# A change to a kernel

A Trainium2 kernel in Tile. Each change is traced through the code before it is run; then its result is given, and at the end why.

## The inputs

From the reference program:

~~~python
D_MODEL = 1024
BATCH = 1
SEQ = 512
DEPTH = 1
SB_HEADS = 8
SB_HEAD_DIM = 64
SB_WIDTH = SB_HEADS * SB_HEAD_DIM
SB_BLOCK = 128
POOL_WINDOWS = (2, 4, 8, 16)
POOL_GROUPS = 4
POOL_GROUP_DIM = 64
POOL_WIDTH = POOL_GROUPS * POOL_GROUP_DIM
GM_GROUPS = 4
GM_GROUP_DIM = 64
GM_WIDTH = GM_GROUPS * GM_GROUP_DIM
GM_CHUNK = 128
N_BRANCH = 3
D_FF = 4 * D_MODEL
RMS_EPS = 1e-6
IN_SIZES = (SB_WIDTH, SB_WIDTH, SB_WIDTH, POOL_WIDTH, GM_WIDTH, GM_WIDTH, N_BRANCH * D_MODEL)
D_IN = sum(IN_SIZES)
IN_SPLITS = tuple(int(s) for s in np.cumsum(IN_SIZES)[:-1])
kernel_name = "hybrid_stickbreak_pool_gmlp_block"
_drawn_inputs = setup_inputs
def setup_inputs(seed: int = 0) -> dict:
    key = jax.random.key(seed)
    ks = jax.random.split(key, 18)
    def nrm(k, shape, scale):
        return jax.random.normal(k, shape, jnp.float32) * scale
    def gain(k, shape):
        return 1.0 + 0.05 * jax.random.normal(k, shape, jnp.float32)
    return {
        "x": nrm(ks[0], (BATCH, SEQ, D_MODEL), 1.0),
        "w_in": nrm(ks[1], (DEPTH, D_MODEL, D_IN), D_MODEL ** -0.5),
        "w_pool": nrm(ks[2], (DEPTH, POOL_GROUPS, POOL_GROUP_DIM, POOL_GROUP_DIM), POOL_GROUP_DIM ** -0.5),
        "pool_scale": gain(ks[3], (DEPTH, POOL_WIDTH)),
        "gm_gain": gain(ks[4], (DEPTH, GM_WIDTH)),
        "w_spatial": nrm(ks[5], (DEPTH, GM_GROUPS, GM_CHUNK, GM_CHUNK), GM_CHUNK ** -0.5),
        "b_spatial": gain(ks[6], (DEPTH, GM_GROUPS, GM_CHUNK)),
        "w_br_sb": nrm(ks[7], (DEPTH, SB_WIDTH, D_MODEL), SB_WIDTH ** -0.5),
        "w_br_pool": nrm(ks[8], (DEPTH, POOL_WIDTH, D_MODEL), POOL_WIDTH ** -0.5),
        "w_br_gm": nrm(ks[9], (DEPTH, GM_WIDTH, D_MODEL), GM_WIDTH ** -0.5),
        "w_out": nrm(ks[10], (DEPTH, D_MODEL, D_MODEL), D_MODEL ** -0.5),
        "g_mix_pre": gain(ks[11], (DEPTH, D_MODEL)),
        "g_mix_post": gain(ks[12], (DEPTH, D_MODEL)),
        "g_ff_pre": gain(ks[13], (DEPTH, D_MODEL)),
        "g_ff_post": gain(ks[14], (DEPTH, D_MODEL)),
        "w_ff_in": nrm(ks[15], (DEPTH, D_MODEL, D_FF), D_MODEL ** -0.5),
        "w_ff_out": nrm(ks[16], (DEPTH, D_FF, D_MODEL), D_FF ** -0.5),
    }
def setup_inputs(seed=0):
    import zlib
    import numpy as np
    out = dict(_drawn_inputs(seed))
    spreads = {}
    factors = {'gm_gain': 4.758, 'b_spatial': 3.078}
    for name, (base, spread) in spreads.items():
        noise = np.random.default_rng([zlib.crc32(name.encode()), seed]).standard_normal(out[name].shape)
        drawn = base * np.exp(spread * noise) if base else spread * noise
        out[name] = __import__('jax').numpy.asarray(drawn.astype(out[name].dtype))
    for name, factor in factors.items():
        out[name] = (out[name] * factor).astype(out[name].dtype)
    return out
~~~

## The kernel

This version passes the check below.

~~~python
from contextlib import ExitStack
from itertools import chain
import concourse.bass as bass
import concourse.tile as tile
from concourse import mybir
from concourse._compat import with_exitstack
from concourse.masks import make_identity
F32 = mybir.dt.float32
F32R = mybir.dt.float32r
BF16 = mybir.dt.bfloat16
I32 = mybir.dt.int32
AF = mybir.ActivationFunctionType
ALU = mybir.AluOpType
PSUM = bass.MemoryType.PSUM
P = 128
T = 512
D = 1024
NT = T // P
KD = D // P
HEADS = 8
DH = 64
FF = 4096
EPS = 1e-6
GELU_C = 0.044715
GELU_S = 1.5957691216057308
C_Q, C_K, C_V, C_P, C_U, C_GV, C_G = 0, 512, 1024, 1536, 1792, 2048, 2304
CHUNK = 1024
AHEAD = 3
NO_SYNC = mybir.DependencyInfo(mybir.DependencyClass.NoSync, mybir.DependencyReason.DATA)
RAW, HL = 3, 6
FILLS = (2, 1, 3, 5)
LEAD = 36
WARM = 6
V_ORDER = """sq00 sq01 rms0 scale00 splitvp scale01 turn00 sq10 sq11 rms1 cols00 hh00 turn01 rest00
             scale10 splitvp cols01 scale11 mm01 turn10 splitvp cols10 mm02 sq20 sq21 rms2 turn11
             cols11 mm10 mm11 scale20 scale21 splitvp mm12 turn20 turn21 cols20 cols21 sq30 sq31
             rms3 mm03 scale30 scale31 mm13 mm20 mm21 turn30 turn31 cols30 cols31 splitv mm22 mm23
             mm30 splitv mm31 mm32 mm33"""
LOADS = (0, "w", 1, "w", "w", 2, 3)
@with_exitstack
def trunk_layer(ctx: ExitStack, tc: tile.TileContext, x, w_in, w_pool, pool_scale, gm_gain,
                w_spatial, b_spatial, w_br_sb, w_br_pool, w_br_gm, w_out, g_mix_pre,
                g_mix_post, g_ff_pre, g_ff_post, w_ff_in, w_ff_out, out):
    nc = tc.nc
    x2 = x[0]
    o2 = out[0]
    cst = ctx.enter_context(tc.tile_pool(name="cst", bufs=1))
    wp = ctx.enter_context(tc.tile_pool(name="wp", bufs=1))
    sb = ctx.enter_context(tc.tile_pool(name="sb", bufs=1))
    sm = ctx.enter_context(tc.tile_pool(name="sm", bufs=4))
    RINGS = {"main": 18, "out": 16, "tmp": 12, "nb": 2, "be": 2}
    def slot(ring, name, dt=F32):
        return sb.tile([P, T], dt, name=name, tag=ring, bufs=RINGS[ring])
    class InOrder:
        def __init__(self, engine, on):
            self.engine, self.on, self.last, self.floor = engine, on, None, None
        def __getattr__(self, name):
            op = getattr(self.engine, name)
            def issue(*args, **kw):
                i = op(*args, **kw).ins
                before = self.last if self.on else self.floor
                if before is not None:
                    tc.add_manual_dep(i, before.name, NO_SYNC, reason="order of the program")
                self.last = i
            return issue
    pe, act, dve, sp = (InOrder(e, True) for e in (nc.tensor, nc.scalar, nc.vector, nc.sync))
    def wide(name, dt=F32R):
        return sb.tile([P, 2 * T], dt, name=name, tag="wide", bufs=2)
    w_in_k = w_in[0].rearrange("(k p) n -> p k n", p=P)
    w_out_k = w_out[0].rearrange("(k p) n -> p k n", p=P)
    ff_in_k = w_ff_in[0].rearrange("(k p) n -> p k n", p=P)
    ff_out_k = w_ff_out[0].rearrange("(k p) n -> p k n", p=P)
    br_sb_k = w_br_sb[0].rearrange("(k p) n -> p k n", p=P)
    br_pool_k = w_br_pool[0].rearrange("(k p) n -> p k n", p=P)
    br_gm_k = w_br_gm[0].rearrange("(k p) n -> p k n", p=P)
    plan = []
    def plan_cols(w, c0, n=256):
        first = len(plan)
        for k in range(0, w.shape[1], CHUNK // n):
            plan.append([w[:, k:k + CHUNK // n, c0:c0 + n]])
        return range(first, len(plan))
    use = {}
    use["v"] = plan_cols(w_in_k, C_V, 512)
    def plan_qk(hp):
        for n, w0 in (("q", C_Q), ("k", C_K)):
            plan.append([w_in_k[:, :, w0 + hp * P:w0 + hp * P + P]])
            use[n, hp] = range(len(plan) - 1, len(plan))
    plan_qk(0)
    use["u"] = plan_cols(w_in_k, C_U)
    use["gv"] = plan_cols(w_in_k, C_GV)
    plan_qk(1)
    use["p"] = plan_cols(w_in_k, C_P)
    plan_qk(2)
    PARTS = 3
    def plan_part(dd, then_qk=False):
        for b in (1, 2):
            use["g", b, dd] = plan_cols(w_in_k, C_G + b * D + dd * 256)
        if then_qk:
            plan_qk(3)
        use["br", dd] = range(len(plan), len(plan) + 1)
        plan.append([br_pool_k[:, :, dd * 256:dd * 256 + 256],
                     br_gm_k[:, :, dd * 256:dd * 256 + 256]])
    for dd in range(PARTS):
        plan_part(dd, dd == 0)
    for dd in range(KD // 2):
        if dd >= PARTS:
            plan_part(dd)
        use["g", 0, dd] = plan_cols(w_in_k, C_G + dd * 256)
        use["sb", dd] = range(len(plan), len(plan) + 1)
        plan.append([br_sb_k[:, :, dd * 256:dd * 256 + 256]])
    for hf in range(2):
        use["wo", hf] = plan_cols(w_out_k, hf * 512, 512)
    NB = 4
    FT = FF // P // NB
    for b in range(NB):
        for f in range(0, FT, 2):
            use["f1", b, f] = plan_cols(ff_in_k, (b * FT + f) * P)
        for hf in range(2):
            use["f2", b, hf] = plan_cols(ff_out_k[:, b * FT:(b + 1) * FT, :], hf * 512, 512)
    loaded, made = [], []
    def load_chunk():
        raw = wp.tile([P, CHUNK], F32, name="raw", bufs=RAW)
        at = 0
        for v in plan[len(loaded)]:
            _, a, b = v.shape
            sp.dma_start(raw[:, at:at + a * b].rearrange("p (a b) -> p a b", a=a), v)
            at += a * b
        loaded.append(raw)
    def split_chunk(engines="v"):
        raw = loaded[len(made)]
        hi = wp.tile([P, CHUNK], F32R, name="whi", bufs=HL)
        lo = wp.tile([P, CHUNK], F32R, name="wlo", bufs=HL)
        for n, e in enumerate(engines):
            c = slice(n * CHUNK // len(engines), (n + 1) * CHUNK // len(engines))
            act.copy(hi[:, c], raw[:, c])
            (nc.gpsimd if e == "p" else dve).tensor_sub(lo[:, c], raw[:, c], hi[:, c].bitcast(F32))
        at = 0
        outs = []
        for v in plan[len(made)]:
            _, a, b = v.shape
            outs.append(tuple(t[:, at:at + a * b].rearrange("p (a b) -> p a b", a=a)
                              for t in (hi, lo)))
            at += a * b
        made.append(outs)
        if len(loaded) < len(plan):
            load_chunk()
    class Weights:
        def __init__(self, key, part=0, keep=True, ahead=AHEAD):
            self.chunks, self.part, self.keep, self.ahead = use[key], part, keep, ahead
            self.tiles = [(i, k) for i in self.chunks
                          for k in range(plan[i][part].shape[1])]
        def __len__(self):
            return len(self.tiles)
        def __getitem__(self, k):
            i, j = self.tiles[k]
            live = self.chunks.start if self.keep else i
            while len(made) < min(len(plan), i + 1 + self.ahead, live + HL):
                split_chunk()
            h, l = made[i][self.part]
            return h[:, j, :], l[:, j, :]
    def split(src, hi, lo, scale=None):
        if scale is None:
            act.copy(hi, src)
            dve.tensor_sub(lo, src, hi.bitcast(F32))
        else:
            act.activation(hi, src, AF.Copy, scale=scale)
            dve.scalar_tensor_tensor(lo, src, scale, hi.bitcast(F32), ALU.mult,
                                           ALU.subtract)
    def mm3(ps, left, right, first, last):
        (lh, ll), (rh, rl) = left, right
        pe.matmul(ps, lhsT=lh, rhs=rh, start=first, stop=False)
        pe.matmul(ps, lhsT=lh, rhs=rl, start=False, stop=False)
        pe.matmul(ps, lhsT=ll, rhs=rh, start=False, stop=last)
    def cut(pair, s):
        return pair[0][:, s], pair[1][:, s]
    def rstd(parts, n, name):
        v = sm.tile([P, 1], F32, name=name + "v")
        dve.tensor_scalar(v, parts[0], 1.0 / n, EPS, ALU.mult, ALU.add)
        for part in parts[1:]:
            w = sm.tile([P, 1], F32, name=name + "v")
            dve.scalar_tensor_tensor(w, part, 1.0 / n, v, ALU.mult, ALU.add)
            v = w
        r = sm.tile([P, 1], F32, name=name + "r")
        nc.gpsimd.tensor_tensor(r, v, mhalf, ALU.pow)
        return r
    def rstd_d(ssq, name):
        return rstd([ssq[:, n:n + 1] for n in range(ssq.shape[1])], D, name)
    def square_sum(src, acc):
        act.activation(slot("tmp", "junk")[:, :src.shape[1]], src, AF.Square, accum_out=acc)
    def rms(xt):
        two = sm.tile([P, 2], F32, name="n2")
        for g in range(2):
            square_sum(xt[g], two[:, g:g + 1])
        return rstd_d(two, "n")
    def scaled(xt, r, gain, g):
        hn = slot("tmp", "hn")
        dve.scalar_tensor_tensor(hn, xt[g], r, gain[g], ALU.mult, ALU.mult)
        return hn
    def transposed(hn, bank):
        pt = bank.rearrange("p (j t) -> p j t", j=4)
        for j in range(4):
            pe.transpose(pt[:, j, :], hn[:, j * P:(j + 1) * P], ident)
        return pt
    def split_to(hT, pt, t, g):
        ks, ts_ = slice(4 * g, 4 * g + 4), slice(t * P, (t + 1) * P)
        split(pt, hT[0][:, ks, ts_], hT[1][:, ks, ts_])
    def load_x(t, ring):
        xt = [slot(ring, "xt") for _ in range(2)]
        for g in range(2):
            sp.dma_start(xt[g], x2[t * P:(t + 1) * P, g * T:(g + 1) * T])
        return xt
    def bcast_row(src, tiles):
        for g, t in enumerate(tiles):
            n = t.shape[1]
            sp.dma_start(
                t, src[g * n:(g + 1) * n].rearrange("(o n) -> o n", o=1).broadcast_to([P, n]))
        return tiles
    psum = ctx.enter_context(tc.tile_pool(name="psum", bufs=1, space=PSUM))
    def bank(tag, name, dt=F32):
        return psum.tile([P, T], dt, name=name, tag=tag,
                         bufs={"mm": 3, "z": 2, "tr": 2, "av": 1}[tag])
    grow = wide("grow", F32)
    dve.memset(grow[:, :T], 0.0)
    nc.gpsimd.memset(grow[:, T:], 0.0)
    act.dma_start(grow[:1, :], g_mix_pre)
    xts = {}
    for what in LOADS:
        if what == "w":
            load_chunk()
        else:
            xts[what] = load_x(what, "out")
    warm = wide("warm", F32).bitcast(BF16)[:, :T]
    dve.memset(warm, 0.0)
    ones = slot("be", "ones")[:, :P]
    dve.memset(ones, 1.0)
    wps = bank("av", "warm")
    for _ in range(WARM):
        pe.matmul(wps, lhsT=warm[:, :P], rhs=warm, start=True, stop=True)
    gpre = [bank("tr", "gpre") for _ in range(2)]
    for g in range(2):
        pe.matmul(gpre[g], lhsT=ones, rhs=grow[:, g * T:(g + 1) * T], start=True, stop=True)
    ident = cst.tile([P, P], F32, name="ident")
    make_identity(nc, ident)
    mhalf = cst.tile([P, 1], F32, name="mhalf")
    nc.gpsimd.memset(mhalf, -0.5)
    zeros = cst.tile([P, 1], F32, name="zeros")
    nc.gpsimd.memset(zeros, 0.0)
    act.activation(sm.tile([P, 1], F32, name="table"), zeros, AF.Sigmoid)
    def act_pair():
        return tuple(sb.tile([P, KD, T], F32R, name=f"hT{n}", tag=f"hT{n}", bufs=1)
                     for n in range(2))
    if True:
        hT = act_pair()
        def h_at(k, ts_=slice(0, T)):
            return hT[0][:, k, ts_], hT[1][:, k, ts_]
        wv = Weights("v", ahead=0)
        vT = [None] * NT
        psv = [None] * NT
        def v_part(t, c, which):
            if which == 0 and c == 0:
                psv[t] = bank("mm", "psv")
            ks, ts_ = range(2 * c, 2 * c + 2), slice(t * P, (t + 1) * P)
            if which == 0:
                for k in ks:
                    pe.matmul(psv[t], lhsT=h_at(k, ts_)[0], rhs=wv[k][0], start=k == 0, stop=False)
                return
            for k in ks:
                pe.matmul(psv[t], lhsT=h_at(k, ts_)[1], rhs=wv[k][0], start=False, stop=False)
            for k in ks:
                pe.matmul(psv[t], lhsT=h_at(k, ts_)[0], rhs=wv[k][1], start=False,
                          stop=k == KD - 1)
            if c == len(use["v"]) - 1:
                vT[t] = [slot("main", "v", F32R).rearrange("p (h a d) -> p h a d", h=4, a=2)
                         for _ in range(2)]
                for g in range(2):
                    split(psv[t][:, g * 256:(g + 1) * 256].rearrange("p (h d) -> p h d", h=4),
                          vT[t][g][:, :, 0, :], vT[t][g][:, :, 1, :])
        two, rs, hns, pts = {}, {}, {}, {}
        for step in V_ORDER.split():
            what = step.rstrip("0123")
            t, g = ([int(c) for c in step[len(what):]] + [0, 0])[:2]
            if what == "sq":
                if g == 0:
                    two[t] = sm.tile([P, 2], F32, name="n2")
                square_sum(xts[t][g], two[t][:, g:g + 1])
            elif what == "rms":
                rs[t] = rstd_d(two[t], "n")
            elif what == "scale":
                hns[t, g] = scaled(xts[t], rs[t], gpre, g)
            elif what == "turn":
                pts[t, g] = transposed(hns[t, g], bank("z", "trx"))
            elif what == "cols":
                split_to(hT, pts[t, g], t, g)
            elif what.startswith("split"):
                split_chunk(what[len("split"):])
            else:
                for which in {"hh": (0,), "rest": (1,), "mm": (0, 1)}[what]:
                    v_part(t, g, which)
        act.on = dve.on = sp.on = False
        sp.floor = sp.last
        def proj(wk, c):
            ps = bank("mm", "psc")
            for k in range(KD):
                mm3(ps, cut(wk[k], slice(c, c + P)), h_at(k), k == 0, k == KD - 1)
                yield
            return ps
        oT = [None] * 4
        qk = [None] * 4
        HALF = (slice(0, DH), slice(DH, P))
        def qk_pair(hp):
            up, dn = HALF
            ps = yield from proj(Weights(("q", hp)), 0)
            xq = [slot("main", "xq", F32R) for _ in range(2)]
            ql = slot("tmp", "ql", F32R)
            act.copy(xq[0], ps)
            dve.tensor_sub(ql, ps, xq[0].bitcast(F32))
            act.copy(xq[1][dn, :], ps[dn, :])
            act.copy(xq[0][dn, :], ql[up, :])
            act.copy(xq[1][up, :], ql[dn, :])
            ps = yield from proj(Weights(("k", hp)), 0)
            kh = [slot("main", "kh", F32R) for _ in range(2)]
            kl = slot("main", "kl", F32R)
            act.copy(kh[0], ps)
            dve.tensor_sub(kl, ps, kh[0].bitcast(F32))
            act.copy(kh[1][up, :], ps[dn, :])
            act.copy(kh[1][dn, :], ps[dn, :])
            act.copy(kh[0][dn, :], ps[up, :])
            qk[hp] = xq, kh, kl
        def stick_scores(hp, i):
            xq, kh, kl = qk[hp]
            n = (i + 1) * P
            tsl = slice(i * P, n)
            zs = [bank("z", "z") for _ in range(2)]
            for j in range(2):
                pe.matmul(zs[j][:, :n], lhsT=xq[j][:, tsl], rhs=kh[j][:, :n], start=True,
                                 stop=False)
            for j in range(2):
                pe.matmul(zs[j][:, :n], lhsT=xq[j][HALF[j], tsl], rhs=kl[HALF[j], :n],
                                 start=False, stop=True)
            res = []
            for j in range(2):
                nb, be = slot("nb", "nb"), slot("be", "be")
                act.activation(nb[:, :n], zs[j][:, :n], AF.Sigmoid, scale=-0.125)
                act.activation(be[:, :n], zs[j][:, :n], AF.Sigmoid, scale=0.125)
                for tile_, fill in ((nb, 1.0), (be, 0.0)):
                    nc.gpsimd.affine_select(tile_[:, n - P:n], tile_[:, n - P:n], [[-1, P]],
                                            ALU.is_ge, fill, base=-1, channel_multiplier=1)
                dve.tensor_tensor_scan(nb[:, :n][:, ::-1], nb[:, :n][:, ::-1],
                                             zeros.broadcast_to([P, n]), 1.0, ALU.mult, ALU.add)
                dve.tensor_mul(be[:, :n - 1], be[:, :n - 1], nb[:, 1:n])
                res.append(be)
            return res
        def stick_transpose(i, be):
            pt = bank("tr", "pt").rearrange("p (s t) -> p s t", s=NT)
            for s in range(i + 1):
                pe.transpose(pt[:, s, :], be[:, s * P:(s + 1) * P], ident)
            a = wide("a").rearrange("p (s a t) -> p s a t", s=NT, a=2)[:, :i + 1]
            split(pt[:, :i + 1, :], a[:, :, 0, :], a[:, :, 1, :])
            return a
        def stick_values(hp, i, parts, of):
            av = bank("av", "av").rearrange("p (j a t) -> p j a t", j=2, a=2)
            for j in range(2):
                hd = 2 * hp + j
                for s in range(i + 1):
                    vv = vT[s][hd // 4][:, hd % 4, :, :].rearrange("p a d -> p (a d)")
                    pe.matmul(av[:, j, :, :], lhsT=vv, rhs=parts[j][:, s, :, :],
                                     start=s == 0, stop=s == i)
            low = slot("tmp", "low")[:DH, :2 * P].rearrange("p (j t) -> p j t", j=2)
            act.copy(low, av[DH:P, :, 0, :])
            dve.tensor_add(low, av[0:DH, :, 0, :], low)
            for j in range(2):
                dve.tensor_add(of[HALF[j], i * P:(i + 1) * P], av[0:DH, j, 1, :],
                                     low[:, j, :])
        def attention(fill):
            units = [(hp, i) for hp in range(4) for i in range(NT)]
            be = parts = of = None
            for u in range(len(units) + 1):
                if u:
                    hp0, i0 = units[u - 1]
                    parts = []
                    for j in range(2):
                        parts.append(stick_transpose(i0, be[j]))
                        fill(FILLS[j])
                if u < len(units):
                    hp, i = units[u]
                    while qk[hp] is None:
                        fill(1)
                    be = stick_scores(hp, i)
                fill(FILLS[2])
                if u:
                    if i0 == 0:
                        of = slot("tmp", "of")
                    stick_values(hp0, i0, parts, of)
                    if i0 == NT - 1:
                        oT[hp0] = slot("out", "oh", F32R), slot("out", "ol", F32R)
                        split(of, *oT[hp0])
                fill(FILLS[3])
        wsr = slot("tmp", "wsr").rearrange("p (g t) -> p g t", g=4)
        sp.dma_start(wsr, w_spatial[0].rearrange("g t p -> t g p"))
        bsp = cst.tile([P, 2, P], F32, name="bsp")
        for g in range(4):
            sp.dma_start(bsp[(g % 2) * DH:(g % 2) * DH + DH, g // 2, :],
                              b_spatial[0, g:g + 1, :].broadcast_to([DH, P]))
        gmg, = bcast_row(gm_gain[0], [cst.tile([P, 256], F32, name="gmg")])
        wsp = slot("out", "wsh", F32R), slot("out", "wsl", F32R)
        def spatial_weights():
            pw = bank("tr", "pw").rearrange("p (g t) -> p g t", g=4)
            for g in range(4):
                pe.transpose(pw[:, g, :], wsr[:, g, :], ident)
            wsf = slot("tmp", "wsf")
            act.copy(wsf, pw.rearrange("p g t -> p (g t)"))
            nc.gpsimd.affine_select(wsf.rearrange("p (g t) -> p g t", g=4),
                                    wsf.rearrange("p (g t) -> p g t", g=4), [[0, 4], [1, P]],
                                    ALU.is_ge, 0.0, base=0, channel_multiplier=-1)
            split(wsf, *wsp)
        def gelu(dst, ps):
            raw, q = slot("tmp", "ge0"), slot("tmp", "ge1")
            act.copy(raw, ps)
            act.activation(q, raw, AF.Square, scale=GELU_C ** 0.5)
            dve.scalar_tensor_tensor(q, q, 1.0, raw, ALU.add, ALU.mult)
            act.activation(q, q, AF.Sigmoid, scale=GELU_S)
            dve.tensor_mul(dst, q, raw)
        gu = [None] * 2
        gm = [None] * 2
        vn = [None] * 2
        def gating_u():
            wk = Weights("u")
            for a in range(2):
                ps = yield from proj(wk, a * P)
                gu[a] = slot("tmp", "gu")
                gelu(gu[a], ps)
        def gating_v():
            wk = Weights("gv")
            for b in range(2):
                ps = bank("mm", "psgv")
                for c in range(2):
                    t = 2 * b + c
                    for k in range(KD):
                        mm3(ps[:, c * 256:(c + 1) * 256], h_at(k, slice(t * P, (t + 1) * P)),
                            wk[k], k == 0, k == KD - 1)
                        if k % 2:
                            yield
                gv = slot("tmp", "gv")
                gelu(gv, ps)
                for c in range(2):
                    cs = slice(c * 256, (c + 1) * 256)
                    ssq = sm.tile([P, 1], F32, name="gssq")
                    act.activation(slot("tmp", "junk")[:, :256], gv[:, cs], AF.Square,
                                         accum_out=ssq)
                    r = rstd([ssq], 256, "g")
                    dve.scalar_tensor_tensor(gv[:, cs], gv[:, cs], r, gmg, ALU.mult,
                                                   ALU.mult)
                vn[b] = slot("out", "vnh", F32R), slot("out", "vnl", F32R)
                split(gv, *vn[b])
        def gating_mix():
            for a in range(2):
                og = slot("tmp", "og")
                for b in range(2):
                    ps = bank("mm", "pmix")
                    for c in range(2):
                        cs = slice(c * 256 + a * P, c * 256 + a * P + P)
                        mm3(ps[:, c * 256:(c + 1) * 256], cut(vn[b], cs),
                            cut(wsp, slice(a * 256, (a + 1) * 256)), True, True)
                    yield
                    pv = ps.rearrange("p (c g t) -> p c g t", c=2, g=2)
                    for j in range(2):
                        rs = slice(j * DH, (j + 1) * DH)
                        dve.tensor_add(
                            og[rs, b * 256:(b + 1) * 256].rearrange("p (c t) -> p c t", c=2),
                            pv[rs, :, j, :], bsp[rs, a:a + 1, :].broadcast_to([DH, 2, P]))
                dve.tensor_mul(og, og, gu[a])
                gm[a] = slot("out", "gmh", F32R), slot("out", "gml", F32R)
                split(og, *gm[a])
        pool = [None] * 2
        wpb = wide("wpb", F32)[:, :2 * P].rearrange("p (a d) -> p a d", a=2)
        wph = cst.tile([P, 2, P], F32R, name="wph")
        wpl = cst.tile([P, 2, P], F32R, name="wpl")
        psc = cst.tile([P, 2], F32, name="psc")
        inv = cst.tile([P, 2, 16], F32, name="inv")
        nc.gpsimd.memset(wpb, 0.0)
        for g in range(4):
            rs = slice((g % 2) * DH, (g % 2) * DH + DH)
            sp.dma_start(wpb[rs, g // 2, rs], w_pool[0, g])
        sp.dma_start(psc, pool_scale[0].rearrange("(a p o) -> p a o", p=P, o=1))
        def pool_constants():
            cnt_i = cst.tile([P, 16], I32, name="cnt_i")
            nc.gpsimd.iota(cnt_i, [[1, 16]], base=1, channel_multiplier=0)
            for g in range(4):
                rs = slice((g % 2) * DH, (g % 2) * DH + DH)
                dve.tensor_scalar(inv[rs, g // 2, :], cnt_i[rs, :], float(2 << g), None,
                                        ALU.min)
            dve.reciprocal(inv, inv)
            split(wpb, wph, wpl)
        pooled_p = [None] * 2
        toks = [None] * 2
        def pooling_in():
            wk = Weights("p")
            for a in range(2):
                toks[a] = slot("tmp", "tok")
                ps = yield from proj(wk, a * P)
                act.copy(toks[a], ps)
        def pool_windows():
            for a in range(2):
                tok = toks[a]
                def shifted_add(src, step, rows):
                    dst = slot("tmp", "win")
                    dve.tensor_add(dst[rows, step:], src[rows, step:], src[rows, :-step])
                    dve.tensor_copy(dst[rows, :step], src[rows, :step])
                    if rows.start:
                        dve.tensor_copy(dst[:rows.start, :], src[:rows.start, :])
                    return dst
                every, upper = slice(0, P), slice(DH, P)
                cur = tok
                for step, rows in (((1, every), (2, every), (4, every), (8, upper)) if a else
                                   ((1, every), (2, upper))):
                    cur = shifted_add(cur, step, rows)
                    yield
                pooled = slot("tmp", "pooled")
                for j in range(2):
                    rs = slice(j * DH, (j + 1) * DH)
                    dve.scalar_tensor_tensor(pooled[rs, :], cur[rs, :],
                                                   1.0 / float(2 << (2 * a + j)), tok[rs, :],
                                                   ALU.mult, ALU.subtract)
                first = sm.tile([P, 16], F32, name="first")
                dve.tensor_mul(first, cur[:, :16], inv[:, a, :])
                dve.tensor_sub(pooled[:, :16], first, tok[:, :16])
                pooled_p[a] = slot("tmp", "ph", F32R), slot("tmp", "pl", F32R)
                split(pooled, *pooled_p[a])
                yield
        def pool_mix():
            for a in range(2):
                mx = bank("mm", "psm")
                mm3(mx, (wph[:, a, :], wpl[:, a, :]), pooled_p[a], True, True)
                yield
                pool[a] = slot("out", "plh", F32R), slot("out", "pll", F32R)
                split(mx, *pool[a], scale=psc[:, a:a + 1])
        accs = [None] * KD
        mT = [None] * KD
        def gate(b, dd):
            wk = Weights(("g", b, dd))
            res = []
            for e in range(2):
                ps = yield from proj(wk, e * P)
                sg = slot("tmp", "sg")
                act.activation(sg, ps, AF.Sigmoid)
                res.append(sg)
            return res
        def branch(w, e, rhs, sg):
            ps = bank("mm", "psb")
            for k in range(len(rhs)):
                mm3(ps, cut(w[k], slice(e * P, (e + 1) * P)), rhs[k], k == 0, k == len(rhs) - 1)
                yield
            dve.tensor_mul(sg, ps, sg)
        sgs = {}
        def gate_of(b, dd):
            sgs[b, dd] = yield from gate(b, dd)
        def merge_two(dd):
            s1, s2 = sgs.pop((1, dd)), sgs.pop((2, dd))
            bp, bg = (Weights(("br", dd), n) for n in range(2))
            for e in range(2):
                yield from branch(bp, e, pool, s1[e])
                yield from branch(bg, e, gm, s2[e])
                dve.tensor_add(s1[e], s1[e], s2[e])
                accs[2 * dd + e] = s1[e]
        def part(dd):
            return chain(gate_of(1, dd), gate_of(2, dd), merge_two(dd))
        def merge_attention(dd):
            s0 = yield from gate(0, dd)
            bs = Weights(("sb", dd))
            for e in range(2):
                d = 2 * dd + e
                yield from branch(bs, e, oT, s0[e])
                dve.tensor_add(s0[e], accs[d], s0[e])
                mT[d] = slot("main", "mh", F32R), slot("main", "ml", F32R)
                split(s0[e], *mT[d])
        def run(work):
            for _ in work:
                pass
        def alongside(work, other, every):
            for n, _ in enumerate(work):
                if n % every == every - 1:
                    next(other, None)
                yield
            run(other)
        work = chain(gating_u(), gating_v(), qk_pair(1),
                     alongside(pooling_in(), gating_mix(), 4),
                     alongside(chain(qk_pair(2), gate_of(1, 0)), pool_windows(), 3),
                     gate_of(2, 0), pool_mix(), qk_pair(3), merge_two(0),
                     *[part(dd) for dd in range(1, PARTS)])
        def fill(n):
            for _ in range(n):
                next(work, None)
        run(qk_pair(0))
        fill(LEAD // 2)
        spatial_weights()
        pool_constants()
        fill(LEAD - LEAD // 2)
        attention(fill)
        run(work)
        for dd in range(KD // 2):
            if dd >= PARTS:
                run(part(dd))
            run(merge_attention(dd))
    x1 = [load_x(t, "out") for t in range(NT)]
    gpost = bcast_row(g_mix_post[0], [slot("nb", "gpost") for _ in range(2)])
    gfpre = bcast_row(g_ff_pre[0], [slot("be", "gfpre") for _ in range(2)])
    gfpost = bcast_row(g_ff_post[0], [wide("gfpost", F32)[:, :T] for _ in range(2)])
    SETS = {"mm": ("mm", "mm", "mm", "av"), "acc": ("z", "z", "tr", "tr")}
    def bank4(which, i, name):
        return bank(SETS[which][i % 4], name)
    WHOLE = slice(0, 512)
    def token_gemm(lhs, key, which, done, by_token, between=None, last=(WHOLE,)):
        wk = Weights(key, keep=by_token)
        n = len(wk)
        ps = [None] * NT
        step = n if by_token else CHUNK // 512
        for k0 in range(0, n, step):
            for t in range(NT):
                ts_ = slice(t * P, (t + 1) * P)
                for c in last if t == NT - 1 else (WHOLE,):
                    if k0 == 0:
                        ps[t] = bank4(which, t, "acc") if c.start == 0 else bank("z", "acc")
                    for k in range(k0, k0 + step):
                        mm3(ps[t][:, c], cut(lhs[k], ts_), cut(wk[k], c), k == 0, k == n - 1)
                        if between:
                            between(t, k)
                    if k0 + step == n:
                        done(t, ps[t], c)
    h2 = act_pair()
    ygs = [[None, None] for _ in range(NT)]
    hns = [None] * NT
    twos = [cst.tile([P, 3 if t == NT - 1 else 2], F32, name=f"two{t}") for t in range(NT)]
    def out_done(hf):
        def done(t, ps, _):
            square_sum(ps, twos[t][:, hf:hf + 1])
            ygs[t][hf] = slot("out", "yg")
            dve.tensor_mul(ygs[t][hf], ps, gpost[hf])
            if hf and t < 2:
                settle(t)
            if hf and t == 2:
                later["r"] = post_r(2)
        return done
    def residual(t, r):
        for g in range(2):
            dve.scalar_tensor_tensor(x1[t][g], ygs[t][g], r, x1[t][g], ALU.mult, ALU.add)
        ssq = sm.tile([P, 2], F32, name="n2")
        for g in range(2):
            square_sum(x1[t][g], ssq[:, g:g + 1])
        return ssq
    def post_r(t):
        return rstd_d(twos[t][:, :2], "p")
    def normed(t, r):
        hns[t] = [scaled(x1[t], r, gfpre, g) for g in range(2)]
    def settle(t):
        normed(t, rstd_d(residual(t, post_r(t)), "n"))
    def turn(t):
        for g in range(2):
            split_to(h2, transposed(hns[t][g], bank4("acc", 2 * t + g, "trx")), t, g)
    later = {}
    def between(t, k):
        if k == 2 and t >= 2:
            turn(t - 2)
        if k == 2 and t == 3:
            split_chunk("pp")
            later["ssq"] = residual(2, later["r"])
    token_gemm(mT, ("wo", 0), "acc", out_done(0), False)
    act.on = dve.on = True
    token_gemm(mT, ("wo", 1), "mm", out_done(1), True, between)
    r2 = rstd_d(later["ssq"], "n")
    r3 = post_r(3)
    normed(2, r2)
    split_chunk("vp")
    normed(3, rstd_d(residual(3, r3), "n"))
    def ff_in(ps, wk, e, ts_):
        for k in range(KD):
            mm3(ps[:, ts_], cut(wk[k], slice(e * P, (e + 1) * P)),
                (h2[0][:, k, ts_], h2[1][:, k, ts_]), k == 0, k == KD - 1)
    def ff_act(ps):
        rl = slot("tmp", "rl")
        act.activation(rl, ps, AF.Relu)
        dve.tensor_mul(rl, rl, rl)
        a = slot("main", "ah", F32R), slot("main", "al", F32R)
        split(rl, *a)
        return a
    HALVES = slice(0, 256), slice(256, 512)
    ys = [[None, None] for _ in range(NT)]
    yg = [[None, None] for _ in range(NT)]
    def finish_out(t):
        r = rstd_d(twos[t], "p")
        rows = slice(t * P, (t + 1) * P)
        for g, c in (0, WHOLE), *((1, c) for c in (HALVES if t == NT - 1 else (WHOLE,))):
            dve.scalar_tensor_tensor(x1[t][g][:, c], yg[t][g][:, c], r, x1[t][g][:, c], ALU.mult,
                                     ALU.add)
            nc.sync.dma_start(o2[rows, g * T + c.start:g * T + c.stop], x1[t][g][:, c])
    for b in range(NB):
        aT = []
        first = 0
        if b == 0:
            first = 4
            halves = slice(0, T // 2), slice(T // 2, T)
            wks = [Weights(("f1", b, f), ahead=2 - f) for f in (0, 2)]
            pss = [bank4("mm", f, "psf") for f in range(first)]
            for f in range(first):
                ff_in(pss[f], wks[f // 2], f % 2, halves[0])
                if f in (1, 2):
                    turn(f + 1)
            for f in range(first):
                if f == 1:
                    Weights(("f1", b, first))[0]
                ff_in(pss[f], wks[f // 2], f % 2, halves[1])
                aT.append(ff_act(pss[f]))
            act.on = dve.on = False
        for f in range(first, FT):
            if f % 2 == 0:
                wk = Weights(("f1", b, f))
            ps = bank4("mm", f, "psf")
            ff_in(ps, wk, f % 2, slice(0, T))
            aT.append(ff_act(ps))
        def ff_done(hf, b=b):
            def done(t, ps, c):
                if b == 0:
                    ys[t][hf] = slot("out", "ys")
                    act.copy(ys[t][hf], ps)
                    return
                y = ys[t][hf]
                dve.tensor_add(y[:, c], ps[:, c], y[:, c])
                if b < NB - 1:
                    return
                n = hf + (c.start > 0)
                square_sum(y[:, c], twos[t][:, n:n + 1])
                if c.start == 0:
                    yg[t][hf] = slot("tmp", "yg")
                dve.tensor_mul(yg[t][hf][:, c], y[:, c], gfpost[hf][:, c])
                if hf and c.stop == 512:
                    finish_out(t)
            return done
        for hf in range(2):
            final = b == NB - 1 and hf == 1
            token_gemm(aT, ("f2", b, hf), ("acc", "mm")[hf], ff_done(hf), final,
                       last=HALVES if final else (WHOLE,))
_INS = ["x", "w_in", "w_pool", "pool_scale", "gm_gain", "w_spatial", "b_spatial", "w_br_sb",
        "w_br_pool", "w_br_gm", "w_out", "g_mix_pre", "g_mix_post", "g_ff_pre", "g_ff_post",
        "w_ff_in", "w_ff_out"]
_OUTS = [((1, 512, 1024), "float32")]
def kernel(**inputs):
    import numpy as _np
    import concourse.bacc as _bacc
    import concourse.tile as _tile
    from concourse import mybir as _mybir
    from concourse.bass_utils import run_bass_kernel_spmd as _run
    nc = _bacc.Bacc("TRN2", target_bir_lowering=False, num_devices=1)
    arrays, args = {}, []
    for name in _INS:
        a = _np.ascontiguousarray(inputs[name])
        arrays[f"in_{name}_dram"] = a
        args.append(nc.dram_tensor(f"in_{name}_dram", a.shape, _mybir.dt.from_np(a.dtype),
                                   kind="ExternalInput").ap())
    for i, (shape, dtype) in enumerate(_OUTS):
        dt = _mybir.dt.from_np(_np.dtype(dtype))
        args.append(nc.dram_tensor(f"out_{i}_dram", shape, dt, kind="ExternalOutput").ap())
    with _tile.TileContext(nc, schedule_with_timeline_sim=True) as tc:
        trunk_layer(tc, *args)
    r = _run(nc, [arrays], core_ids=[0])
    return r.results[0]["out_0_dram"]
~~~

## The check

Each version is built for the chip and then run in the instruction-level simulator with its race detector on. The run must end, and the outputs must be finite and agree with the reference within bounds. A version can fail by a data race, a semaphore race, a deadlock, NaN or inf, wrong values, a read of memory that it has not written, or a refusal by the build. The simulator fills memory that was never written with NaN and refuses most reads of bytes that still belong to an earlier tile. Tile gives a tile its slot at its first write; tiles of one tag take their slots in the order in which the code first writes them, while other ready work may be reordered; a deadlock over slots is found when the kernel is built.

## Change 1, to the kernel above

~~~diff
--- before.py
+++ after.py
@@ -171,6 +171,7 @@
         pe.matmul(ps, lhsT=lh, rhs=rh, start=first, stop=False)
         pe.matmul(ps, lhsT=lh, rhs=rl, start=False, stop=False)
         pe.matmul(ps, lhsT=ll, rhs=rh, start=False, stop=last)
+    HALVES = slice(0, 256), slice(256, 512)
     def cut(pair, s):
         return pair[0][:, s], pair[1][:, s]
     def rstd(parts, n, name):
@@ -192,9 +193,11 @@
         for g in range(2):
             square_sum(xt[g], two[:, g:g + 1])
         return rstd_d(two, "n")
-    def scaled(xt, r, gain, g):
+    WHOLE = slice(0, 512)
+    def scaled(xt, r, gain, g, pieces=(WHOLE,)):
         hn = slot("tmp", "hn")
-        dve.scalar_tensor_tensor(hn, xt[g], r, gain[g], ALU.mult, ALU.mult)
+        for c in pieces:
+            dve.scalar_tensor_tensor(hn[:, c], xt[g][:, c], r, gain[g][:, c], ALU.mult, ALU.mult)
         return hn
     def transposed(hn, bank):
         pt = bank.rearrange("p (j t) -> p j t", j=4)
@@ -237,8 +240,12 @@
     for _ in range(WARM):
         pe.matmul(wps, lhsT=warm[:, :P], rhs=warm, start=True, stop=True)
     gpre = [bank("tr", "gpre") for _ in range(2)]
-    for g in range(2):
-        pe.matmul(gpre[g], lhsT=ones, rhs=grow[:, g * T:(g + 1) * T], start=True, stop=True)
+    def spread_gain(n):
+        g, c = divmod(n, 2)
+        pe.matmul(gpre[g][:, HALVES[c]], lhsT=ones, rhs=grow[:, n * 256:(n + 1) * 256],
+                  start=True, stop=True)
+    for n in range(3):
+        spread_gain(n)
     ident = cst.tile([P, P], F32, name="ident")
     make_identity(nc, ident)
     mhalf = cst.tile([P, 1], F32, name="mhalf")
@@ -286,9 +293,11 @@
             elif what == "rms":
                 rs[t] = rstd_d(two[t], "n")
             elif what == "scale":
-                hns[t, g] = scaled(xts[t], rs[t], gpre, g)
+                hns[t, g] = scaled(xts[t], rs[t], gpre, g, (WHOLE,) if t else HALVES)
             elif what == "turn":
                 pts[t, g] = transposed(hns[t, g], bank("z", "trx"))
+                if (t, g) == (0, 0):
+                    spread_gain(3)
             elif what == "cols":
                 split_to(hT, pts[t, g], t, g)
             elif what.startswith("split"):
@@ -608,7 +617,6 @@
     SETS = {"mm": ("mm", "mm", "mm", "av"), "acc": ("z", "z", "tr", "tr")}
     def bank4(which, i, name):
         return bank(SETS[which][i % 4], name)
-    WHOLE = slice(0, 512)
     def token_gemm(lhs, key, which, done, by_token, between=None, last=(WHOLE,)):
         wk = Weights(key, keep=by_token)
         n = len(wk)
@@ -682,7 +690,6 @@
         a = slot("main", "ah", F32R), slot("main", "al", F32R)
         split(rl, *a)
         return a
-    HALVES = slice(0, 256), slice(256, 512)
     ys = [[None, None] for _ in range(NT)]
     yg = [[None, None] for _ in range(NT)]
     def finish_out(t):
~~~

### Trace

1. The diff, hunk by hunk.
 - Hunk 1: `HALVES = slice(0, 256), slice(256, 512)` is now defined beside `mm3`, a Python name only.
 - Hunk 2: `WHOLE` is defined before `scaled`, which gains `pieces`. It issues one `scalar_tensor_tensor` per piece over `hn[:, c]`, `xt[g][:, c]`, `gain[g][:, c]`.
 - Hunk 3: the two 512-column broadcasts into the `gpre` banks (tag `tr`, bufs 2) become `spread_gain(n)`, 256 columns each. Only n = 0, 1, 2 are issued here.
 - Hunk 4: the `scale` step uses `HALVES` when t is 0. The `turn` step issues `spread_gain(3)` after `turn00`'s transposes.
 - Hunks 5 and 6: the later definitions of `WHOLE` and `HALVES` go.

2. Names. `scaled` takes `WHOLE` as a default evaluated at its own `def`, and `WHOLE` is bound one line above. `token_gemm`'s default `last=(WHOLE,)` is evaluated later in the same function, so it finds the binding. `finish_out` and the final `last=HALVES` use the moved `HALVES`. The attention code's `HALF` is a different name with 64-row slices. In the block b == 0, `halves` is lower case and local in use. No name is missing or overwritten.

3. Indices of `spread_gain`. `divmod(n, 2)` gives:
 - n = 0: g 0, columns 0:256, from `grow[:, 0:256]`.
 - n = 1: g 0, columns 256:512, from `grow[:, 256:512]`.
 - n = 2: g 1, columns 0:256, from `grow[:, 512:768]`.
 - n = 3: g 1, columns 256:512, from `grow[:, 768:1024]`.
 
 `grow` is 2 * 512 = 1024 columns wide, so the last slice ends at its edge. The four pieces cover both banks once, with the right gain columns. Each output is 256 fp32 = 1 KiB inside one 2 KiB bank. The operands are SBUF tiles of 128 partitions and the output is PSUM, which is legal for TensorE.

4. Does a second `start=True` in one bank harm the first half? The Trainium skill's PSUM page says that `first_mm` clears the written bits of the whole bank on the quadrants written, and leaves the data alone. Nothing accumulates here: each piece is one matmul with `start=True, stop=True`. So n = 1 leaves columns 0:256 of `gpre[0]` readable, and n = 3 would leave those of `gpre[1]` readable. The arithmetic of the split is sound.

5. Operands of the split `scaled`. For (0, 0) the pieces are 0:256 and 256:512 of `hn`, `xt[0]` and `gpre[0]`. Only one tensor input, the gain, is in PSUM; `xt` is in SBUF and `r` is a [P, 1] pointer scalar. Together the two pieces write all 512 columns of `hn` before `transposed` reads them. For t > 0, `WHOLE` reproduces the old extent. At `normed`, the default also gives 0:512. Legal and complete as far as `hn` goes.

6. Who writes each half of `gpre` before its first read? The steps of `V_ORDER` from the start are: `sq00 sq01 rms0 scale00 splitvp scale01 turn00`. By hand:
 - Before the loop: `spread_gain(0)`, `(1)`, `(2)`. `gpre[0]` has columns 0:512 written; `gpre[1]` has columns 0:256 written.
 - `scale00`: reads `gpre[0][:, 0:256]` and `gpre[0][:, 256:512]`. Both are written by n = 0 and n = 1.
 - `splitvp`: `split_chunk("vp")`, which touches `raw`, `whi`, `wlo` only.
 - `scale01`: t is 0 and g is 1, so the pieces are `HALVES`. The first reads `gpre[1][:, 0:256]`, written by n = 2. The second reads `gpre[1][:, 256:512]`. Its writer is n = 3.
 - `turn00`: four transposes, then, as `(t, g) == (0, 0)`, `spread_gain(3)`.
 
 The call for n = 3 therefore stands one step after the read that needs it.

7. Might the scheduler move the matmul in front of that read? Dependencies are recorded from the order in which the code makes the accesses. When the second piece of `scale01` is traced, no write of columns 256:512 of `gpre[1]` has been recorded, so it has nothing to wait for there beyond what the bank-level dependency on n = 2 gives. When `spread_gain(3)` is traced, it overlaps an earlier read and gets a write-after-read dependency on it. The matmul is held behind the read, so the wrong order is enforced on every schedule. `pe` also sits in program order: n = 3 is chained behind `turn00`'s four transposes.

8. What do those 1 KiB per partition hold at the read? `gpre` is the first pair of tiles of tag `tr`, which has two slots. Earlier PSUM work is `wps`, tag `av`, in a bank of its own. The other `tr` users, `pt` and `pw` among them, come much later. `transposed(...)` in this phase uses tag `z`. So no instruction has written columns 256:512 of that bank before `scale01`. The simulator holds it as never-written memory, NaN. Without a guard, the NaN would enter `hn`, then `turn01`, `cols01` and `hT` for token tile 0, and every projection of those tokens. The read itself comes first.

9. Is there a cycle of waits that would stop the build earlier? n = 3 waits for `scale01` on VectorE; `scale01` waits for `rs[0]`, `xts[0]` and the `hn` slot, none of which depend on n = 3. Of the `hns` tiles, `turn00` needs `hns[0, 0]` only. The `hn` slots of tag `tmp` number 12, and few are in use here. `dve` in-order edges put `scale01` ahead of `cols00`, while n = 3 is ahead of `v_part`'s matmuls; both chains run forward. No deadlock.

10. Other readers of `gpre[1]`: `scale11`, `scale21` and `scale31` come after `turn00` in the order and would read all 512 columns with the write-to-read dependency in place. `grow` stays live until n = 3 reads it, so the reuse of its `wide` slot is ordered behind n = 3. PSUM collisions: n = 3 writes the bank that `scale01` reads, and the dependency in step 7 separates them. Only token tile 0, half 1, is affected.

11. Weighing. The certain fault, met at the seventh VectorE-side step of the kernel's opening, is `scale01` reading `gpre[1][:, 256:512]` before any instruction has written it. No legal reordering helps, since the later write is bound behind the read. No space, name, legality or deadlock fault precedes it. The forecast is a failure by a read of unwritten PSUM; a NaN verdict would be the second candidate, if only the values were caught.

Verdict before the run: it reads memory that it has not written, or goes out of bounds (chance of passing: 2 in 100).

### Result

The version read memory that it had not written, or went out of bounds.

~~~text
RuntimeError: Attempt to read data for psum tensor gpre_108 (id: 3) accessed memory that's uninitialized
~~~

## Trying a fix

Steps 6 and 7 found it: `gpre_108` is `gpre[1]`, whose columns 256:512 `scale01` reads before `spread_gain(3)`. Placing `turn00` before `scale01` supplies the write and keeps it behind the first transposes, where the change wanted it.

~~~diff
--- before.py
+++ after.py
@@ -32,5 +32,5 @@
 LEAD = 36
 WARM = 6
-V_ORDER = """sq00 sq01 rms0 scale00 splitvp scale01 turn00 sq10 sq11 rms1 cols00 hh00 turn01 rest00
+V_ORDER = """sq00 sq01 rms0 scale00 splitvp turn00 scale01 sq10 sq11 rms1 cols00 hh00 turn01 rest00
              scale10 splitvp cols01 scale11 mm01 turn10 splitvp cols10 mm02 sq20 sq21 rms2 turn11
              cols11 mm10 mm11 scale20 scale21 splitvp mm12 turn20 turn21 cols20 cols21 sq30 sq31
~~~

`turn00` needs only `hns[0, 0]`, `ident` and a `z` bank, so it can precede `scale01`. The orders within TensorE and VectorE stay as they were, and so do the first writes of each tag. The new wait runs from `scale00` through `turn00` and `spread_gain(3)` to `scale01`, with no edge back. The remaining risk is a second fault in the split broadcasts, which step 4 makes unlikely. Chance of passing: 95 in 100.

The patched version passed the check.

The pass confirms that each piece of the gain is written before its first read, and that a second `start=True` in one bank leaves the first half usable in the simulator; the patched version was not run on a chip. The patch cures the fault and keeps the four pieces. It gives up the freedom of `scale01` to run before `turn00`'s transposes. `range(4)` before the loop would also supply the write, but without the deferral.

## Why change 1 failed

The deciding rule comes from the code and the Tile description: dependencies follow the traced accesses, so a write traced after a read is ordered behind it. Before the change, one matmul per bank wrote all 512 columns of each `gpre` tile ahead of the loop.

A chip would be harmed too (not run). The Trainium skill's PSUM page says that nothing resets PSUM data within a process, and that the first kernel in a fresh one reads 0.0. Columns 768:1024 of the first 128 tokens would be scaled by leftover values or by zero.

The trace in hindsight. The forecast was right. Steps 6 and 7 decided it, the second by closing the escape through reordering. One side statement is false. Step 11 calls `scale01` "the seventh VectorE-side step"; it is the sixth entry of `V_ORDER`, and the two `sq` entries before it run on ScalarE through `act.activation`. Nothing rests on that count. The result settles step 11's choice between an uninitialized read and a later NaN: the read was refused first. Step 9's finding of no deadlock agrees with the program having reached the simulator. The failing run left step 4's second `start=True` in one bank open; the patched version keeps all four pieces and passed, which agrees with that step.

To carry over. When one producer is cut into pieces and some are moved into a step-ordered loop, list for each piece its first read, and check that the piece is issued before that read in program order, here the order of the steps in `V_ORDER` and of the calls within a step.
